# A change to a kernel

A Trainium2 kernel in Tile. Each change is traced through the code before it is run; then its result is given, and at the end why.

## The inputs

From the reference program:

~~~python
D_MODEL = 1024
BATCH = 1
SEQ = 256
DEPTH = 2
N_MIXERS = 2
ATTN_HEADS = 16
ATTN_HEAD_DIM = D_MODEL // ATTN_HEADS
ROT_DIM = ATTN_HEAD_DIM // 4
ROPE_THETA = 500000.0
MOBA_BLOCK = 256
MOBA_TOPK = 3
Q_CHUNK = 64
MLSTM_HEADS = 8
MLSTM_QK_DIM = D_MODEL // (2 * MLSTM_HEADS)
MLSTM_V_DIM = D_MODEL // MLSTM_HEADS
MLSTM_CHUNK = 64
GATE_SOFTCAP = 15.0
MLSTM_IN_WIDTH = 2 * MLSTM_HEADS * MLSTM_QK_DIM + MLSTM_HEADS * MLSTM_V_DIM + D_MODEL + 2 * MLSTM_HEADS
D_FF = ((8 * D_MODEL + 3 * 256 - 1) // (3 * 256)) * 256
RMS_EPS = 1e-6
kernel_name = "hybrid_moba_mlstm_swiglu"
_drawn_inputs = setup_inputs
def setup_inputs(seed: int = 0) -> dict:
    key = jax.random.key(seed)
    ks = jax.random.split(key, 16)
    n_attn = (DEPTH + 1) // 2
    n_mlstm = DEPTH // 2
    out_scale = (2 * DEPTH) ** -0.5
    def dense(k, shape, fan_in, scale=1.0):
        return jax.random.normal(k, shape, jnp.float32) * (scale * fan_in ** -0.5)
    def gain(k, shape):
        return 1.0 + 0.02 * jax.random.normal(k, shape, jnp.float32)
    x = jax.random.normal(ks[0], (BATCH, SEQ, D_MODEL), jnp.float32)
    attn_norm = gain(ks[1], (n_attn, D_MODEL))
    attn_w_qkv = dense(ks[2], (n_attn, D_MODEL, 3 * D_MODEL), D_MODEL)
    attn_w_o = dense(ks[3], (n_attn, D_MODEL, D_MODEL), D_MODEL, out_scale)
    mlstm_norm = gain(ks[4], (n_mlstm, D_MODEL))
    mlstm_w_in = dense(ks[5], (n_mlstm, D_MODEL, MLSTM_IN_WIDTH), D_MODEL)
    i_bias = 0.1 * jax.random.normal(ks[6], (n_mlstm, MLSTM_HEADS), jnp.float32)
    f_bias = (jnp.linspace(3.0, 6.0, MLSTM_HEADS, dtype=jnp.float32)[None, :]
              + 0.1 * jax.random.normal(ks[7], (n_mlstm, MLSTM_HEADS), jnp.float32))
    mlstm_b_gates = jnp.concatenate([i_bias, f_bias], axis=-1)
    mlstm_head_norm = gain(ks[8], (n_mlstm, D_MODEL))
    mlstm_w_out = dense(ks[9], (n_mlstm, D_MODEL, D_MODEL), D_MODEL, out_scale)
    ffn_norm = gain(ks[10], (DEPTH, D_MODEL))
    ffn_w_gate_up = dense(ks[11], (DEPTH, D_MODEL, 2 * D_FF), D_MODEL)
    ffn_w_down = dense(ks[12], (DEPTH, D_FF, D_MODEL), D_FF, out_scale)
    final_norm = gain(ks[13], (D_MODEL,))
    return {"x": x, "attn_norm": attn_norm, "attn_w_qkv": attn_w_qkv, "attn_w_o": attn_w_o,
            "mlstm_norm": mlstm_norm, "mlstm_w_in": mlstm_w_in, "mlstm_b_gates": mlstm_b_gates,
            "mlstm_head_norm": mlstm_head_norm, "mlstm_w_out": mlstm_w_out,
            "ffn_norm": ffn_norm, "ffn_w_gate_up": ffn_w_gate_up, "ffn_w_down": ffn_w_down,
            "final_norm": final_norm}
def setup_inputs(seed=0):
    import zlib
    import numpy as np
    out = dict(_drawn_inputs(seed))
    spreads = {}
    factors = {'attn_norm': 8.0,
     'mlstm_norm': 4.339,
     'mlstm_head_norm': 8.0,
     'ffn_norm': 4.773,
     'final_norm': 2.739}
    for name, (base, spread) in spreads.items():
        noise = np.random.default_rng([zlib.crc32(name.encode()), seed]).standard_normal(out[name].shape)
        drawn = base * np.exp(spread * noise) if base else spread * noise
        out[name] = __import__('jax').numpy.asarray(drawn.astype(out[name].dtype))
    for name, factor in factors.items():
        out[name] = (out[name] * factor).astype(out[name].dtype)
    return out
~~~

## The kernel

This version passes the check below. Parts that the changes do not touch are left out, as marked.

~~~python
from contextlib import ExitStack
from heapq import heappop, heappush
from itertools import islice
import concourse.bass as bass
import concourse.tile as tile
from concourse import mybir
from concourse._compat import with_exitstack
F32 = mybir.dt.float32
F32R = mybir.dt.float32r
BF16 = mybir.dt.bfloat16
AF = mybir.ActivationFunctionType
ALU = mybir.AluOpType
PSUM = bass.MemoryType.PSUM
P = 128
S = 256
NF = 8
NJ = 22
EPS = 1e-6
LOOK = 4
A_LOOK = 4
ORDER = (0, 4, 5, 6, 1, 7, 1)
V1 = 4
WBUFS = 8
RAW = 4
LAG = 6
WARM = 16
A_D1, A_X, A_D2, A_N, A_D3, A_L, A_D4, A_O1, A_O2 = 0.5, 1, 3, 1, 1, 1.5, 0.5, 1, 1
A_O3, A_D5, A_D6, A_E, A_R, A_S, A_S2, A_W = 1, 2, 0, 1, 5, 6, 1.5, 1
A_START, A_STEP, A_T, A_V = 26, 3.0, 8, 14
M_START, M_STEP, M_A, M_B, M_C, M_G2, M_G3 = 32, 5, 1.5, 12, 22, 23, 28
C_COS, C_SIN, C_AMASK, C_ID = 0, 256, 512, 768
C_EMASK, C_TRIU, C_TRIS, C_ID2, C_END = 896, 1152, 1280, 1408, 1416
V_ATTN, V_FFN0, V_MLSTM, V_FFN1, V_HEAD, V_BIAS, V_END = 0, 8, 16, 24, 32, 40, 56
def unit_names():
    def each(name, ids):
        return [(name, i, h) for i in ids for h in range(2)]
    def outer(name):
        return [(name + "*", k, 0) for k in range(NF)]
    def a_units():
        n, v = [], each("av", range(4))
        parts = {0: [v[0:4]], 1: [v[4:4 + V1 // 4], v[4 + V1 // 4:]]}
        for i in ORDER:
            n += parts[i].pop(0) if i < 4 else each("aqk", [i])
        return n
    def ffn(l):
        n = outer(f"gu{l}")
        nd = 0
        for j in range(4, NJ):
            while nd <= j - LAG and j >= 6:
                n.append((f"d{l}", nd // 2, nd % 2))
                nd += 1
            n += each(f"gu{l}", [j])
        return n + [(f"d{l}", i // 2, i % 2) for i in range(nd, NJ)]
    n = outer("aqk") + a_units() + each("ao", range(4)) + ffn(0)
    n += outer("mqk") + each("mv", (0, 1)) + each("mo", (0, 1)) + each("mv", (2, 3)) + each("mo", (2, 3))
    n += each("mout", range(4)) + ffn(1)
    return n
@with_exitstack
def trunk_kernel(ctx: ExitStack, tc: tile.TileContext, x, w, wg, fw, tab, out):
# ... lines 60 to 62 left out
    const = ctx.enter_context(tc.tile_pool(name="const", bufs=1))
    pad_pool = ctx.enter_context(tc.tile_pool(name="pad", bufs=1))
    def pad(pool, n):
        t = pool.tile([P, n], F32, name=f"pad{len(pads)}", bufs=1)
        nc.gpsimd.memset(t[:, 0:1], 0.0)
        pads.append(t)
    pads = []
    pad(pad_pool, 56)
    raw_pool = ctx.enter_context(tc.tile_pool(name="raw", bufs=RAW))
    w_pool = ctx.enter_context(tc.tile_pool(name="wsplit", bufs=WBUFS))
    xp = ctx.enter_context(tc.tile_pool(name="xp", bufs=1))
    sm = ctx.enter_context(tc.tile_pool(name="small", bufs=2))
    ps_pool = ctx.enter_context(tc.tile_pool(name="ps", bufs=4, space=PSUM))
    acc_pool = ctx.enter_context(tc.tile_pool(name="acc", bufs=4, space=PSUM))
    ctx.enter_context(tc.manual_schedule(engines={mybir.EngineType.PE}))
    vector_scalar = {mybir.EngineType.DVE, mybir.EngineType.Activation}
    def ps_tile():
        return ps_pool.tile([P, 512], F32, name="ps", tag="ps")
    def acc_tile():
        return acc_pool.tile([P, 512], F32, name="acc", tag="acc")
    warm = const.tile([P, S], BF16, name="warm")
    nc.gpsimd.memset(warm, 0.0)
    wps = acc_tile()
    for _ in range(WARM):
        nc.tensor.matmul(wps[:, 0:S], lhsT=warm[:, 0:P], rhs=warm, start=True, stop=True)
    dummy = const.tile([P, 1], F32, name="dummy")
# ... lines 89 to 91 left out
    XV = xp.tile([P, V_END + NF * S], F32, name="XV")
    vt = XV[:, 0:V_END]
    X = XV[:, V_END:].rearrange("p (f t) -> p f t", f=NF)
    tab_t = const.tile([P, C_END], F32, name="tab_t")
    raws = []
    split = {}
    def pieces(c):
        return (slice(0, S), slice(S, 1024)) if c == 0 else (slice(0, 1024),)
    def load(upto):
        while len(raws) < min(upto, len(names)):
            c = len(raws)
            raw = raw_pool.tile([P, 1024], F32, name="raw", tag="raw")
# ... lines 104 to 113 left out
    def low(c, sl):
        wh, wl = split[c]
        nc.vector.tensor_sub(wl[:, sl], raws[c][:, sl], wh[:, sl].bitcast(F32))
    def prefetch(upto, lag=0):
        for c in range(len(split), min(upto, len(names))):
            load(c + RAW - 1)
            wh, wl = (w_pool.tile([P, 1024], F32R, name=a, tag=a) for a in ("wh", "wl"))
            split[c] = (wh, wl)
            cuts = (0, S, 512, 1024) if c == 0 else (0, 512, 1024) if c == 1 else (0, 1024)
            for sl in map(slice, cuts, cuts[1:]):
                nc.scalar.copy(wh[:, sl], raws[c][:, sl])
                lows.append((c, sl))
                if len(lows) > lag:
                    low(*lows.pop(0))
                if c < NF and sl.start == 0:
                    n0.feed(c)
        while len(lows) > lag:
            low(*lows.pop(0))
    wlag = [0]
    look = [LOOK]
    def unit(name, i, h):
        c = index[(name, i, h)]
        prefetch(c + 1 + look[0], wlag[0])
        return split[c]
# ... lines 138 to 141 left out
    meancol = const.tile([P, 1], F32, name="meancol")
    nc.gpsimd.memset(meancol, 1.0 / 1024.0)
    mhalf = const.tile([P, 2], F32, name="mhalf")
    nc.gpsimd.memset(mhalf, -0.5)
    def mm(o, lhsT, rhs, start, stop):
        nc.tensor.matmul(o, lhsT=lhsT, rhs=rhs, start=start, stop=stop, skip_group_check=True)
    def mm3(o, a, b, start, stop):
        mm(o, a[0], b[0], start, False)
        mm(o, a[0], b[1], False, False)
        mm(o, a[1], b[0], False, stop)
    class Norm:
        def __init__(self, col):
            self.col = col
            self.h = xp.tile([P, NF, S], F32R, name="xh", tag="xh")
            self.l = xp.tile([P, NF, S], F32R, name="xl", tag="xl")
            self.ssum = None
            self.order = ExitStack()
        def feed(self, f):
            wc = vt[:, self.col + f:self.col + f + 1]
            nc.scalar.activation(self.h[:, f], X[:, f], AF.Copy, scale=wc)
            nc.vector.scalar_tensor_tensor(out=self.l[:, f], in0=X[:, f], scalar=wc,
                                           in1=self.h[:, f].bitcast(F32), op0=ALU.mult, op1=ALU.subtract)
        def square(self, f):
            xs = X[:, f:f + 2].rearrange("p f t -> p (f t)")
            if self.ssum is None:
                self.ssum = sm.tile([P, 512], F32, name="ssum", tag="ssum", bufs=1)
                nc.scalar.activation(self.ssum, xs, AF.Square)
            else:
                sq = sm.tile([P, 512], F32, name="sq", tag="sq")
                nc.scalar.activation(sq, xs, AF.Square)
                nc.gpsimd.tensor_add(self.ssum, self.ssum, sq)
            if f == NF - 2:
                nc.gpsimd.tensor_add(self.ssum[:, 0:S], self.ssum[:, 0:S], self.ssum[:, S:512])
        def mean(self):
            ms = acc_tile()
            for t in range(2):
                mm(ms[:, t:t + 1], self.ssum[:, t * P:(t + 1) * P], meancol, True, True)
            self.r = sm.tile([P, 2], F32, name="r", tag="r")
            nc.vector.tensor_scalar(self.r, ms[:, 0:2], EPS, None, op0=ALU.add)
            nc.gpsimd.tensor_tensor(out=self.r, in0=self.r, in1=mhalf, op=ALU.pow)
        def rows(self):
            pb = acc_tile()
            for t in range(2):
                nc.tensor.transpose(pb[:, t * P:(t + 1) * P], self.r[:, t:t + 1].to_broadcast([P, P]), ident)
            self.R = sm.tile([P, S], F32, name="R", tag="R", bufs=1)
            nc.scalar.copy(self.R, pb[:, 0:S])
        def R2(self):
            return self.R.unsqueeze(1).to_broadcast([P, 2, S])
        def x(self, f):
            return (self.h[:, f], self.l[:, f])
        def xt(self, f, t):
            return (self.h[:, f, t * P:(t + 1) * P], self.l[:, f, t * P:(t + 1) * P])
    def pair_block(name, i, n, bank):
        for k in range(NF):
            if k % 4 == 0:
                u = unit(name, i, k // 4)
            for g in range(2):
                o = (k % 4) * S + g * P
                mm3(bank[:, g * S:(g + 1) * S], (u[0][:, o:o + P], u[1][:, o:o + P]), n.x(k),
                    k == 0 and g == 0, k == NF - 1)
            yield
    def first_block(name, n, hooks={}):
        banks = [ps_tile() for _ in range(4)]
        for k in range(NF):
            u = unit(name + "*", k, 0)
            for i in range(4):
                for g in range(2):
                    o = i * S + g * P
                    mm3(banks[i][:, g * S:(g + 1) * S], (u[0][:, o:o + P], u[1][:, o:o + P]), n.x(k),
                        k == 0 and g == 0, k == NF - 1)
            if k == 0:
                n.order.close()
                for f in range(0, NF, 2):
                    n.square(f)
            if k == (5 if n is n0 else 4):
                n.mean()
            if k == 6:
                n.rows()
            if k in hooks:
                hooks[k]()
        return banks
    def tok_block(name, i0, n, evict, later):
        banks = [acc_tile() for _ in range(2)]
        for k in range(NF):
            if k % 2 == 0:
                u = unit(name, i0 + k // 4, k // 2 % 2)
            for t in range(2):
                wh, wl = (a[:, (k % 2) * 512:(k % 2 + 1) * 512] for a in u)
                mm3(banks[t], n.xt(k, t), (wh, wl), k == 0, k == NF - 1)
                yield
        later(evict, i0 // 2, banks)
    class Stream:
        def __init__(self, *gens):
            self.gens = list(gens)
            self.pos = 0
            self.queue = []
            self.count = 0
        def at(self, pos, f, *args):
            heappush(self.queue, (pos, self.count, f, args))
            self.count += 1
        def later(self, d, f, *args):
            self.at(self.pos + d, f, *args)
        def when(self, pos, ready, f, *args):
            def attempt():
                if ready():
                    f(*args)
                else:
                    self.later(0.5, attempt)
            self.at(pos, attempt)
        def step(self):
            while self.gens:
                ready, gen = self.gens[0]
                if not ready():
                    return False
                self.gens[0] = (always, gen)
                if next(gen, self) is not self:
                    self.pos += 1
                    return True
                self.gens.pop(0)
            return False
        def run(self):
            while self.queue:
                if self.pos < self.queue[0][0] and self.step():
                    continue
                pos, _, f, args = heappop(self.queue)
                self.pos = max(self.pos, pos)
                f(*args)
            while self.step():
                pass
    def always():
        return True
    def out_tiles(acc, u, rhs, first, last, fs=range(NF)):
        for f in fs:
            o = f * P
            mm3(acc[f // 2][:, (f % 2) * S:(f % 2 + 1) * S], (u[0][:, o:o + P], u[1][:, o:o + P]), rhs,
                first and f % 2 == 0, last)
    def out_steps(acc, name, i, src):
        u, rhs = unit(name, i // 2, i % 2), src.pop(i)
        for b in range(4):
            out_tiles(acc, u, rhs, False, False, fs=(2 * b, 2 * b + 1))
            yield
    def out_start(acc, name, src):
        steps = []
        for bs in ((0, 1), (2, 3)):
            acc.extend(acc_tile() for _ in bs)
            for i in range(2):
                if bs[0] == 0:
                    steps.append((unit(name, 0, i), src.pop(i)))
                u, rhs = steps[i]
                for b in bs:
                    out_tiles(acc, u, rhs, i == 0, False, fs=(2 * b, 2 * b + 1))
                    yield
    def residual(acc, b):
        xs = X[:, 2 * b:2 * b + 2].rearrange("p f t -> p (f t)")
        nc.vector.tensor_add(xs, xs, acc[b])
# ... lines 297 to 309 left out
    def tok_tiles(acc, u, h, t, c, last):
        sl, cs = slice(t * P, (t + 1) * P), slice(c * 512, (c + 1) * 512)
        mm3(acc[2 * t + c], (h[0][:, sl], h[1][:, sl]), (u[0][:, cs], u[1][:, cs]), False, last)
    def finish_last(acc, steps, fwb, fp):
        for t in range(2):
            ss = sm.tile([P, 4], F32, name="ss", tag="fss")
            y = fp.tile([P, 1024], F32, name="yout", tag="yout")
            for c in range(2):
# ... lines 318 to 320 left out
                sq = fp.tile([P, 512], F32, name="fsq", tag="fsq")
# ... lines 322 to 327 left out
            for c in range(2):
# ... lines 329 to 334 left out
                nc.sync.dma_start(out=out[t * P:(t + 1) * P, cs], in_=y[:, cs])
    n = n0 = Norm(V_ATTN)
    prefetch(NF - 1)
    banks = first_block("aqk", n)
    gw = const.tile([P, NF, 16], F32, name="gw")
    nc.sync.dma_start(out=gw, in_=wg)
    gws = const.tile([P, NF, 32], F32R, name="gws")
    nc.scalar.copy(gws[:, :, 0:16], gw)
    nc.vector.tensor_sub(gws[:, :, 16:32], gw, gws[:, :, 0:16].bitcast(F32))
    emask = const.tile([P, S], BF16, name="emask")
    nc.gpsimd.tensor_copy(emask, tab_t[:, C_EMASK:C_EMASK + S])
    idb = const.tile([P, P], BF16, name="idb")
# ... lines 347 to 349 left out
    sel = const.tile([P, 8], F32R, name="sel")
    nc.gpsimd.tensor_copy(sel, tab_t[:, C_ID2:C_ID2 + 8])
    AR = const.tile([P, 384], F32R, name="AR")
    nc.gpsimd.memset(AR.bitcast(F32), 0.0)
    def stacks(pool, mv, bufs, ubufs=2, later=None):
        u = pool.tile([P, 1024], F32R, name="u", tag="u", bufs=ubufs)
        nc.scalar.copy(u[:, 0:512], mv)
        st = pool.tile([P, 2, 768], F32R, name="stk", tag="stk", bufs=bufs)
        def rest():
            nc.vector.tensor_sub(u[:, 512:1024], mv, u[:, 0:512].bitcast(F32))
            for hh in range(2):
                r = slice(hh * 64, hh * 64 + 64)
                nc.sync.dma_start(out=st[0:64, hh].bitcast(F32), in_=u[r, 0:768].bitcast(F32))
                nc.sync.dma_start(out=st[64:128, hh, 0:512].bitcast(F32), in_=u[r, 512:1024].bitcast(F32))
                nc.sync.dma_start(out=st[64:128, hh, 512:768].bitcast(F32), in_=u[r, 0:256].bitcast(F32))
        if later is None:
            rest()
        else:
            later(rest)
        return st
    def dots(o, T, a0, na, m0, nm):
        a = T[:, 256 + a0:256 + a0 + na]
        mm(o, a, T[:, m0:m0 + nm], True, False)
        mm(o, a, T[:, 512 + m0:512 + m0 + nm], False, True)
    with ExitStack() as actx:
        ap = actx.enter_context(tc.tile_pool(name="attn", bufs=3))
        ap1 = actx.enter_context(tc.tile_pool(name="attn1", bufs=1))
        Cr = ap1.tile([P, S], F32, name="Cr")
        Sr = ap1.tile([P, S], F32, name="Sr")
# ... lines 379 to 381 left out
        VT = ap1.tile([P, 2, 16, P], F32R, name="VT")
        swap = [8 + i if i < 8 else i - 8 if i < 16 else i for i in range(32)]
        st = {}
        def rotary(hp, bank):
            b3 = bank.rearrange("p (g t) -> p g t", g=2)
            qk = ap.tile([P, 512], F32, name="qk", tag="qk", bufs=2)
            sh = ap.tile([P, 512], F32, name="sh", tag="sh", bufs=2)
            qk3, sh3 = (a.rearrange("p (g t) -> p g t", g=2) for a in (qk, sh))
            nc.vector.stream_shuffle(sh, bank, swap)
            nc.vector.tensor_mul(qk3, b3, Cr.unsqueeze(1).to_broadcast([P, 2, S]))
            nc.gpsimd.tensor_mul(sh3, sh3, Sr.unsqueeze(1).to_broadcast([P, 2, S]))
            nc.gpsimd.tensor_add(qk, qk, sh)
            def stack():
                st[hp] = stacks(ap, qk, 3, later=lambda f: main.later(A_S2, lambda: (f(), stacked.add(hp))))
            main.later(A_S, stack)
        evicted = set()
        stacked = set()
        def v_evict(n0, banks, part=0):
            for t in range(2):
                dst = VT[:, t, n0 * 8:n0 * 8 + 8].rearrange("p (h two) d -> p h (two d)", two=2)
                hi = dst.rearrange("p h (c d) -> p h c d", d=64)[:, :, 0::3]
                src = banks[t].rearrange("p (h two d) -> p h two d", two=2, d=64)
                if part == 0:
                    nc.scalar.activation(hi, src, AF.Copy, scale=n.r[:, t:t + 1])
                    continue
                for o in range(2):
                    nc.vector.scalar_tensor_tensor(out=dst[:, :, 64 + o * 64:128 + o * 64], in0=src[:, :, o],
                                                   scalar=n.r[:, t:t + 1], in1=hi[:, :, o].bitcast(F32),
                                                   op0=ALU.mult, op1=ALU.subtract)
            if part == 0:
                main.later(A_E, v_evict, n0, banks, 1)
            else:
                evicted.add(n0)
        pr = {}
        def scores(h):
            T = st[h // 2][:, h % 2]
            sc = ps_tile()
            dots(sc[:, 0:P], T, 0, P, 0, P)
            dots(sc[:, P:384], T, P, P, 0, S)
            main.later(A_D1, softmax, h, sc)
        def softmax(h, sc):
            mx = sm.tile([P, 2], F32, name="mx", tag="mx", bufs=3)
            ss = sm.tile([P, 2], F32, name="ss", tag="ss", bufs=3)
            pt = ap.tile([P, 384], F32, name="p", tag="p", bufs=5)
            for t, sl, ms in ((1, slice(P, 384), slice(0, S)), (0, slice(0, P), slice(P, S))):
                nc.vector.tensor_tensor_reduce(out=pt[:, sl], in0=sc[:, sl], in1=amask[:, ms], scale=-0.125,
                                               scalar=3.0e38, op0=ALU.add, op1=ALU.min, accum_out=mx[:, t:t + 1])
            main.later(A_X, exps, h, pt, mx, ss)
        def exps(h, pt, mx, ss):
            for t, sl in ((1, slice(P, 384)), (0, slice(0, P))):
                nc.scalar.activation(pt[:, sl], pt[:, sl], AF.Exp, bias=mx[:, t:t + 1], scale=-1.0,
                                     accum_out=ss[:, t:t + 1])
            main.later(A_D2, recip, h, pt, ss)
        def recip(h, pt, ss):
            nc.vector.reciprocal(ss, ss)
            main.later(A_N, normalize, h, pt, ss)
        def normalize(h, pt, ss):
            for t, sl in ((0, slice(0, P)), (1, slice(P, 384))):
                nc.scalar.activation(pt[:, sl], pt[:, sl], AF.Copy, scale=ss[:, t:t + 1])
            pr[h] = pt
        pT = {}
        def transposes(h):
            pt = pr.pop(h)
            tp = ps_tile()
            for i in range(3):
                nc.tensor.transpose(tp[:, i * P:(i + 1) * P], pt[:, i * P:(i + 1) * P], ident)
            main.later(A_D3, halves, h, tp)
        def halves(h, tp):
            ph = ap.tile([P, 384], F32R, name="ph", tag="ph", bufs=3)
            pl = ap.tile([P, 384], F32R, name="pl", tag="pl", bufs=3)
            nc.scalar.copy(ph, tp[:, 0:384])
            main.later(A_L, lows_p, h, tp, ph, pl)
        def lows_p(h, tp, ph, pl):
            pT[h] = (ph, pl)
            nc.vector.tensor_sub(pl, tp[:, 0:384], ph.bitcast(F32))
        ot = {}
        pair = {}
        def values(h):
            hp, hh = h // 2, h % 2
            if hh == 0:
                pair[hp] = ps_tile()
            po = pair[hp]
            c = hh * S
            a = pT.pop(h)
            mm(po[:, c:c + S], VT[:, 0, h], a[0][:, 0:S], True, False)
            mm(po[:, c:c + S], VT[:, 0, h], a[1][:, 0:S], False, False)
            mm(po[:, c + P:c + S], VT[:, 1, h], a[0][:, S:384], False, False)
            mm(po[:, c + P:c + S], VT[:, 1, h], a[1][:, S:384], False, True)
            if hh == 0:
                return
            main.later(A_D4, heads_out, hp, po)
        def heads_out(hp, po):
            o = ap.tile([P, S], F32, name="o", tag="o", bufs=2)
            for hh in range(2):
                r, q = slice(hh * 64, hh * 64 + 64), slice(64 - hh * 64, 128 - hh * 64)
                nc.scalar.copy(o[r, :], po[q, hh * S:(hh + 1) * S])
            main.later(A_O1, out_sum, hp, po, o)
        def out_sum(hp, po, o):
            for hh in range(2):
                r = slice(hh * 64, hh * 64 + 64)
                nc.vector.tensor_add(o[r, :], po[r, hh * S:(hh + 1) * S], o[r, :])
            main.later(A_O2, out_split, hp, o)
        def out_split(hp, o):
            oh = ap.tile([P, S], F32R, name="oh", tag="oh", bufs=4)
            ol = ap.tile([P, S], F32R, name="ol", tag="ol", bufs=4)
            nc.scalar.copy(oh, o)
            main.later(A_O3, out_low, hp, o, oh, ol)
        def out_low(hp, o, oh, ol):
            nc.vector.tensor_sub(ol, o, oh.bitcast(F32))
            ot[hp] = (oh, ol)
        def qk(hp):
            b = ps_tile()
            yield from pair_block("aqk", hp, n, b)
            main.later(A_D5, rotary, hp, b)
        acc = []
        blocks = [tok_block("av", 2 * i, n, v_evict, lambda *a: main.later(A_D6, *a)) for i in range(2)]
        parts = {0: [blocks[0]], 1: [islice(blocks[1], V1), blocks[1]]}
        main = Stream(*[(always, parts[i].pop(0) if i < 4 else qk(i)) for i in ORDER],
                      ((lambda: 0 in ot and 1 in ot), out_start(acc, "ao", ot)), *[((lambda hp=hp: hp in ot), out_steps(acc, "ao", hp, ot)) for hp in range(2, 7)])
        for hp in range(4):
            main.at(A_R * hp, rotary, hp, banks[hp])
        for h in range(16):
            s0 = A_START + A_STEP * h
            main.when(s0, lambda h=h: h // 2 in stacked, scores, h)
            main.when(s0 + A_T, lambda h=h: h in pr, transposes, h)
            main.when(s0 + A_V, lambda h=h: h in pT and h // 8 in evicted, values, h)
        with tc.manual_schedule(engines=vector_scalar):
            wlag[0], look[0] = A_W, A_LOOK
            main.run()
            wlag[0], look[0] = 0, LOOK
            prefetch(len(split))
        n = finish(acc, [(unit("ao", 3, 1), ot.pop(7))], V_FFN0)
    def ffn(l, n, fp, col):
        hid = {}
        last_phase = col is None
        if last_phase:
            fwb = fp.tile([P, 1024], F32, name="fwb", bufs=1)
            nc.sync.dma_start(out=fwb, in_=fw)
        def post(j, bank):
            t = fp.tile([P, 512], F32, name="tgu", tag="tgu", bufs=2)
            nc.vector.tensor_mul(t.rearrange("p (g t) -> p g t", g=2), bank.rearrange("p (g t) -> p g t", g=2),
                                 n.R2())
            s = fp.tile([P, S], F32, name="sil", tag="sil", bufs=2)
            nc.scalar.activation(s, t[:, 0:S], AF.Silu)
            hd = fp.tile([P, S], F32, name="hd", tag="hd", bufs=2)
            nc.vector.tensor_mul(hd, s, t[:, S:512])
            hh = fp.tile([P, S], F32R, name="hh", tag="hh", bufs=7)
            hl = fp.tile([P, S], F32R, name="hl", tag="hl", bufs=7)
            nc.scalar.copy(hh, hd)
            nc.vector.tensor_sub(hl, hd, hh.bitcast(F32))
            hid[j] = (hh, hl)
        banks = first_block(f"gu{l}", n)
        for j in range(4):
            post(j, banks[j])
        acc = []
        def down(j):
            u = unit(f"d{l}", j // 2, j % 2)
            if not acc:
                acc.extend(acc_tile() for _ in range(4))
                if last_phase:
                    for b in range(4):
                        t, c = b // 2, b % 2
                        for i in range(4):
                            nc.tensor.matmul(acc[b][:, i * P:(i + 1) * P], lhsT=X[:, 4 * c + i, t * P:(t + 1) * P],
                                             rhs=ident, start=i == 0, stop=False, is_transpose=True,
                                             skip_group_check=True)
            if last_phase:
                for b in range(4):
                    tok_tiles(acc, u, hid[j], b // 2, b % 2, False)
                hid.pop(j)
            else:
                out_tiles(acc, u, hid.pop(j), j == 0, False)
        nd = 0
        for j in range(4, NJ):
            while nd <= j - LAG and j >= 6:
                down(nd)
                nd += 1
            b = ps_tile() if j > 4 else acc_tile()
            for _ in pair_block(f"gu{l}", j, n, b):
                pass
            post(j, b)
        last = (NJ - 2, NJ - 1) if last_phase else (NJ - 1,)
        while nd < last[0]:
            down(nd)
            nd += 1
        steps = [(unit(f"d{l}", j // 2, j % 2), hid.pop(j)) for j in last]
        if last_phase:
            return finish_last(acc, steps, fwb, fp)
        return finish(acc, steps, col)
    with tc.tile_pool(name="ffn0", bufs=2) as fp:
        n = ffn(0, n, fp, V_MLSTM)
    with ExitStack() as mctx:
        mp = mctx.enter_context(tc.tile_pool(name="ml", bufs=2))
        m1 = mctx.enter_context(tc.tile_pool(name="ml1", bufs=1))
        pad(m1, 48)
        VV = m1.tile([P, 2, 8, 258], F32R, name="VV")
        nc.gpsimd.memset(VV[:, :, :, 128:129].bitcast(F32), 1.0)
        nc.gpsimd.memset(VV[:, :, :, 257:258].bitcast(F32), 0.0)
        og = m1.tile([P, 2, 1024], F32, name="og")
        graw = m1.tile([32, S], F32, name="graw", tag="rows")
        def gates_0():
            gp = acc_tile()
            for k in range(NF):
                for i in range(2):
                    mm(gp[0:32, 0:S], gws[:, k], n.x(k)[i], k == 0 and i == 0, k == NF - 1 and i == 1)
            nc.scalar.copy(graw, gp[0:32, 0:S])
        G = m1.tile([P, 2, 16], F32, name="G")
        logf = m1.tile([P, 2, 8], F32, name="logf")
        bias = m1.tile([P, 3, 8], F32, name="bias")
        em = m1.tile([P, 2, 8], F32, name="em")
        def gates_1():
# ... lines 593 to 604 left out
            e = m1.tile([P, 2, 8], F32, name="ge")
            nc.vector.scalar_tensor_tensor(out=e, in0=gf, scalar=-1.0, in1=gf, op0=ALU.mult, op1=ALU.max)
            nc.scalar.activation(e, e, AF.Exp, scale=-1.0)
            d = m1.tile([P, 2, 8], F32, name="gd")
            z = m1.tile([P, 2, 8], F32, name="gz")
# ... lines 610 to 612 left out
            z2 = m1.tile([P, 2, 8], F32, name="gz2")
            nc.vector.tensor_mul(z2, z, z)
            p = m1.tile([P, 2, 8], F32, name="gpoly")
# ... lines 616 to 622 left out
        banks = first_block("mqk", n, {4: gates_0, 6: gates_1})
        mst = {}
        for hp in range(4):
            qkt = m1.tile([P, 512], F32, name=f"mqk{hp}")
            nc.vector.tensor_mul(qkt.rearrange("p (g t) -> p g t", g=2),
                                 banks[hp].rearrange("p (g t) -> p g t", g=2), n.R2())
            mst[hp] = qkt
        def v_evict2(i, banks):
            for t in range(2):
                src = banks[t].rearrange("p (h d) -> p h d", d=P)
                vh = VV[:, t, 4 * i:4 * i + 4, 0:P]
                vl = VV[:, t, 4 * i:4 * i + 4, 129:257]
                nc.scalar.activation(vh, src, AF.Copy, scale=n.r[:, t:t + 1])
                nc.vector.scalar_tensor_tensor(out=vl, in0=src, scalar=n.r[:, t:t + 1], in1=vh.bitcast(F32),
                                               op0=ALU.mult, op1=ALU.subtract)
        zrow = m1.tile([8, S], F32, name="zrow")
        nc.gpsimd.memset(zrow, 0.0)
        mrow = m1.tile([8, S], F32, name="mrow")
        frow = m1.tile([8, S], F32, name="frow")
        def gates_2():
# ... lines 643 to 651 left out
            rows = m1.tile([8, 512], F32, name="rows", tag="rows")
# ... lines 653 to 662 left out
        def gates_3():
            mp_ = ps_tile()
            for t in range(2):
                nc.tensor.transpose(mp_[:, t * 8:(t + 1) * 8], mrow[:, t * P:(t + 1) * P], ident[0:8, 0:8])
            nc.scalar.activation(em.rearrange("p a b -> p (a b)"), mp_[:, 0:16], AF.Exp, scale=-2.0)
        pmat = {}
        def heads_e(h):
            ep = ps_tile()
            mm(ep[:, 0:384], sel[:, h:h + 1].to_broadcast([P, P]), AR, True, False)
            mm(ep[:, 0:S], idb, emask, False, True)
            E = mp.tile([P, 384], F32, name="E", tag="E", bufs=2)
            for i, b in enumerate((1, 0, 2)):
                nc.scalar.activation(E[:, i * P:(i + 1) * P], ep[:, i * P:(i + 1) * P], AF.Exp,
                                     bias=bias[:, b, h:h + 1])
            pmat[h] = E
        def heads_a(h):
            E = pmat[h]
            T = mst[h // 2][:, h % 2]
            sp = ps_tile()
            dots(sp[:, P:384], T, 0, P, 0, S)
            dots(sp[:, 0:P], T, P, P, P, P)
            nc.vector.scalar_tensor_tensor(out=E, in0=sp[:, 0:384], scalar=0.125, in1=E, op0=ALU.mult, op1=ALU.mult)
            ph = mp.tile([P, 384], F32R, name="mph", tag="mph", bufs=3)
            pl = mp.tile([P, 384], F32R, name="mpl", tag="mpl", bufs=3)
            nc.scalar.copy(ph, E)
            nc.vector.tensor_sub(pl, E, ph.bitcast(F32))
            pmat[h] = (ph, pl)
        ym = {}
        hpre = {}
        def heads_b(h, t):
            if t == 0:
                hpre[h] = (mp.tile([P, 2, 144], F32, name="hpre", tag="hpre", bufs=2)[:, :, 0:129],
                           sm.tile([P, 8], F32, name="hsc", tag="hsc", bufs=3))
            ph, pl = pmat[h]
            hp_, sc = hpre[h]
            sq = mp.tile([P, P], F32, name="hsq", tag="hsq", bufs=1)
# ... lines 699 to 713 left out
            y = mp.tile([P, 2, P], F32, name="y", tag="y", bufs=3)
# ... lines 715 to 719 left out
        def heads_c(h):
            y = ym.pop(h)
            tp = ps_tile()
            for t in range(2):
                nc.tensor.transpose(tp[:, t * P:(t + 1) * P], y[:, t], ident)
            yh = mp.tile([P, S], F32R, name="yh", tag="yh", bufs=5)
            yl = mp.tile([P, S], F32R, name="yl", tag="yl", bufs=5)
            hn = vt[:, V_HEAD + h:V_HEAD + h + 1]
            nc.scalar.activation(yh, tp[:, 0:S], AF.Copy, scale=hn)
            nc.vector.scalar_tensor_tensor(out=yl, in0=tp[:, 0:S], scalar=hn, in1=yh.bitcast(F32), op0=ALU.mult,
                                           op1=ALU.subtract)
            yt[h] = (yh, yl)
        def o_evict(i, banks):
            rh = sm.tile([P, 2], F32, name="rh", tag="rh")
            nc.vector.tensor_scalar(rh, n.r, 0.5, None, op0=ALU.mult)
            for t in range(2):
                o = og[:, t, i * 512:(i + 1) * 512]
                nc.scalar.activation(o, banks[t], AF.Tanh, scale=rh[:, t:t + 1])
                nc.vector.tensor_scalar(o, o, 0.5, 0.5, op0=ALU.mult, op1=ALU.add)
        acc = []
        main = Stream((always, tok_block("mv", 0, n, v_evict2, lambda *a: main.later(0, *a))), (always, tok_block("mo", 0, n, o_evict, lambda *a: main.later(0, *a))),
                      (always, tok_block("mv", 2, n, v_evict2, lambda *a: main.later(0, *a))), (always, tok_block("mo", 2, n, o_evict, lambda *a: main.later(0, *a))),
                      ((lambda: 0 in yt and 1 in yt), out_start(acc, "mout", yt)), *[((lambda h=h: h in yt), out_steps(acc, "mout", h, yt)) for h in range(2, 7)])
        def m_stacks(hp):
            mst[hp] = stacks(mp, mst[hp], 2, 1)
        main.at(M_G2, gates_2)
        main.at(M_G3, gates_3)
        for hp in range(4):
# ... lines 748 to 758 left out
    with tc.tile_pool(name="ffn1", bufs=2) as fp:
        ffn(1, n, fp, None)
def _tables():
# ... lines 762 to 776 left out
    t[:, C_EMASK:C_EMASK + S] = np.tile(np.where(i <= j, 0.0, -30000.0), (1, 2))
# ... lines 778 to 783 left out
def _chunks(d):
    import numpy as np
    def cols(a, c0, c1):
        return a[:, c0:c1].reshape(8, P, c1 - c0).transpose(1, 0, 2)
    def pair(a, ca, cb, h):
        u = np.stack([cols(a, ca, ca + P), cols(a, cb, cb + P)], axis=2)
        return u[:, 4 * h:4 * h + 4].reshape(P, 1024)
    def wide(a, c0, i, h):
        k = (i % 2) * 4 + h * 2
        return cols(a, c0 + (i // 2) * 512, c0 + (i // 2) * 512 + 512)[:, k:k + 2].reshape(P, 1024)
    def rows(a, i, h):
        return a[(2 * i + h) * P:(2 * i + h + 1) * P]
    wq, wo = d["attn_w_qkv"][0], d["attn_w_o"][0]
    wi, wu = d["mlstm_w_in"][0], d["mlstm_w_out"][0]
    out = []
    pairs = {"aqk": (wq, 1024, 0), "mqk": (wi, 0, 512)}
    for l in range(2):
        pairs[f"gu{l}"] = (d["ffn_w_gate_up"][l], 0, 2816)
    for n, i, h in unit_names():
        if n.endswith("*"):
            a, ca, cb = pairs[n[:-1]]
            c = np.stack([a[i * P:(i + 1) * P, c0:c0 + 512].reshape(P, 4, P) for c0 in (ca, cb)], axis=2)
            c = c.reshape(P, 1024)
        elif n in pairs:
# ... lines 808 to 823 left out
def kernel(**inputs):
# ... lines 825 to 828 left out
    def col(v):
        return v.reshape(8, P).T
# ... lines 831 to 843 left out
    args = [nc.dram_tensor(k, v.shape, mybir.dt.from_np(v.dtype), kind="ExternalInput").ap()
            for k, v in arrays.items()]
    args.append(nc.dram_tensor("out", (S, 1024), F32, kind="ExternalOutput").ap())
# ... lines 847 to 851 left out
~~~

## The check

Each version is built for the chip and then run in the instruction-level simulator with its race detector on. The run must end, and the outputs must be finite and agree with the reference within bounds. A version can fail by a data race, a semaphore race, a deadlock, NaN or inf, wrong values, a read of memory that it has not written, or a refusal by the build. The simulator fills memory that was never written with NaN and refuses most reads of bytes that still belong to an earlier tile. Tile gives a tile its slot at its first write; tiles of one tag take their slots in the order in which the code first writes them, while other ready work may be reordered; a deadlock over slots is found when the kernel is built.

## Change 1, to the kernel above

~~~diff
--- before.py
+++ after.py
@@ -18,15 +18,12 @@
 EPS = 1e-6
 LOOK = 4
 A_LOOK = 4
-ORDER = (0, 4, 5, 6, 1, 7, 1)
-V1 = 4
 WBUFS = 8
 RAW = 4
 LAG = 6
 WARM = 16
-A_D1, A_X, A_D2, A_N, A_D3, A_L, A_D4, A_O1, A_O2 = 0.5, 1, 3, 1, 1, 1.5, 0.5, 1, 1
-A_O3, A_D5, A_D6, A_E, A_R, A_S, A_S2, A_W = 1, 2, 0, 1, 5, 6, 1.5, 1
-A_START, A_STEP, A_T, A_V = 26, 3.0, 8, 14
+A_PAIR = (9, 18, 27, 36, 48, 57, 65, 73)
+A_U, A_T, A_V, A_W = -4, 6, 12, 1
 M_START, M_STEP, M_A, M_B, M_C, M_G2, M_G3 = 32, 5, 1.5, 12, 22, 23, 28
 C_COS, C_SIN, C_AMASK, C_ID = 0, 256, 512, 768
 C_EMASK, C_TRIU, C_TRIS, C_ID2, C_END = 896, 1152, 1280, 1408, 1416
@@ -36,12 +33,6 @@
         return [(name, i, h) for i in ids for h in range(2)]
     def outer(name):
         return [(name + "*", k, 0) for k in range(NF)]
-    def a_units():
-        n, v = [], each("av", range(4))
-        parts = {0: [v[0:4]], 1: [v[4:4 + V1 // 4], v[4 + V1 // 4:]]}
-        for i in ORDER:
-            n += parts[i].pop(0) if i < 4 else each("aqk", [i])
-        return n
     def ffn(l):
         n = outer(f"gu{l}")
         nd = 0
@@ -51,7 +42,8 @@
                 nd += 1
             n += each(f"gu{l}", [j])
         return n + [(f"d{l}", i // 2, i % 2) for i in range(nd, NJ)]
-    n = outer("aqk") + a_units() + each("ao", range(4)) + ffn(0)
+    n = outer("aqkv") + each("aqk", [2]) + each("av", [2]) + each("aqk", [3]) + each("av", [3])
+    n += each("aqk", range(4, 8)) + each("ao", range(4)) + ffn(0)
     n += outer("mqk") + each("mv", (0, 1)) + each("mo", (0, 1)) + each("mv", (2, 3)) + each("mo", (2, 3))
     n += each("mout", range(4)) + ffn(1)
     return n
@@ -200,15 +192,17 @@
                 mm3(bank[:, g * S:(g + 1) * S], (u[0][:, o:o + P], u[1][:, o:o + P]), n.x(k),
                     k == 0 and g == 0, k == NF - 1)
             yield
-    def first_block(name, n, hooks={}):
+    def first_block(name, n, hooks={}, pairs=4):
         banks = [ps_tile() for _ in range(4)]
         for k in range(NF):
             u = unit(name + "*", k, 0)
-            for i in range(4):
+            for i in range(pairs):
                 for g in range(2):
                     o = i * S + g * P
                     mm3(banks[i][:, g * S:(g + 1) * S], (u[0][:, o:o + P], u[1][:, o:o + P]), n.x(k),
                         k == 0 and g == 0, k == NF - 1)
+            for t in range(4 - pairs):
+                mm3(banks[pairs + t], n.xt(k, t), (u[0][:, 512:1024], u[1][:, 512:1024]), k == 0, k == NF - 1)
             if k == 0:
                 n.order.close()
                 for f in range(0, NF, 2):
@@ -335,7 +329,7 @@
                 nc.sync.dma_start(out=out[t * P:(t + 1) * P, cs], in_=y[:, cs])
     n = n0 = Norm(V_ATTN)
     prefetch(NF - 1)
-    banks = first_block("aqk", n)
+    banks = first_block("aqkv", n, pairs=2)
     gw = const.tile([P, NF, 16], F32, name="gw")
     nc.sync.dma_start(out=gw, in_=wg)
     gws = const.tile([P, NF, 32], F32R, name="gws")
@@ -381,60 +375,68 @@
         pad(ap1, 16)
         VT = ap1.tile([P, 2, 16, P], F32R, name="VT")
         swap = [8 + i if i < 8 else i - 8 if i < 16 else i for i in range(32)]
-        st = {}
+        rq = {}
         def rotary(hp, bank):
             b3 = bank.rearrange("p (g t) -> p g t", g=2)
-            qk = ap.tile([P, 512], F32, name="qk", tag="qk", bufs=2)
+            qk = ap.tile([P, 512], F32, name="qk", tag="qk", bufs=3)
             sh = ap.tile([P, 512], F32, name="sh", tag="sh", bufs=2)
             qk3, sh3 = (a.rearrange("p (g t) -> p g t", g=2) for a in (qk, sh))
             nc.vector.stream_shuffle(sh, bank, swap)
             nc.vector.tensor_mul(qk3, b3, Cr.unsqueeze(1).to_broadcast([P, 2, S]))
             nc.gpsimd.tensor_mul(sh3, sh3, Sr.unsqueeze(1).to_broadcast([P, 2, S]))
             nc.gpsimd.tensor_add(qk, qk, sh)
-            def stack():
-                st[hp] = stacks(ap, qk, 3, later=lambda f: main.later(A_S2, lambda: (f(), stacked.add(hp))))
-            main.later(A_S, stack)
+            rq[hp] = qk
+        us = {}
+        def split_qk(hp):
+            qk = rq.pop(hp)
+            u = ap.tile([P, 1024], F32R, name="u", tag="u", bufs=3)
+            nc.scalar.copy(u[:, 0:512], qk)
+            def low_u():
+                nc.vector.tensor_sub(u[:, 512:1024], qk, u[:, 0:512].bitcast(F32))
+                us[hp] = u
+            main.later(1.5, low_u)
         evicted = set()
-        stacked = set()
-        def v_evict(n0, banks, part=0):
-            for t in range(2):
-                dst = VT[:, t, n0 * 8:n0 * 8 + 8].rearrange("p (h two) d -> p h (two d)", two=2)
-                hi = dst.rearrange("p h (c d) -> p h c d", d=64)[:, :, 0::3]
-                src = banks[t].rearrange("p (h two d) -> p h two d", two=2, d=64)
+        def v_evict(i, banks, part=0):
+            for t in range(2):
+                dst = VT[:, t, i * 8:i * 8 + 8]
+                src = banks[t].rearrange("p (h d) -> p h d", d=64)
                 if part == 0:
-                    nc.scalar.activation(hi, src, AF.Copy, scale=n.r[:, t:t + 1])
-                    continue
-                for o in range(2):
-                    nc.vector.scalar_tensor_tensor(out=dst[:, :, 64 + o * 64:128 + o * 64], in0=src[:, :, o],
-                                                   scalar=n.r[:, t:t + 1], in1=hi[:, :, o].bitcast(F32),
-                                                   op0=ALU.mult, op1=ALU.subtract)
+                    nc.scalar.activation(dst[:, :, 0:64], src, AF.Copy, scale=n.r[:, t:t + 1])
+                else:
+                    nc.vector.scalar_tensor_tensor(out=dst[:, :, 64:128], in0=src, scalar=n.r[:, t:t + 1],
+                                                   in1=dst[:, :, 0:64].bitcast(F32), op0=ALU.mult, op1=ALU.subtract)
             if part == 0:
-                main.later(A_E, v_evict, n0, banks, 1)
+                main.later(1, v_evict, i, banks, 1)
             else:
-                evicted.add(n0)
-        pr = {}
-        def scores(h):
-            T = st[h // 2][:, h % 2]
-            sc = ps_tile()
-            dots(sc[:, 0:P], T, 0, P, 0, P)
-            dots(sc[:, P:384], T, P, P, 0, S)
-            main.later(A_D1, softmax, h, sc)
+                evicted.add(i)
+        def scores(hp):
+            u = us.pop(hp)
+            sc = [ps_tile() for _ in range(2)]
+            for o, a0, nm in ((0, 0, P), (P, P, S)):
+                for i, (al, ml) in enumerate(((0, 0), (0, 1), (1, 0))):
+                    for hh in range(2):
+                        r = slice(hh * 64, hh * 64 + 64)
+                        mm(sc[hh][:, o:o + nm], u[r, al * 512 + S + a0:al * 512 + S + a0 + P],
+                           u[r, ml * 512:ml * 512 + nm], i == 0, i == 2)
+            for hh in range(2):
+                main.later(0.5 + hh, softmax, 2 * hp + hh, sc[hh])
         def softmax(h, sc):
             mx = sm.tile([P, 2], F32, name="mx", tag="mx", bufs=3)
             ss = sm.tile([P, 2], F32, name="ss", tag="ss", bufs=3)
-            pt = ap.tile([P, 384], F32, name="p", tag="p", bufs=5)
+            pt = ap.tile([P, 384], F32, name="p", tag="p", bufs=4)
             for t, sl, ms in ((1, slice(P, 384), slice(0, S)), (0, slice(0, P), slice(P, S))):
                 nc.vector.tensor_tensor_reduce(out=pt[:, sl], in0=sc[:, sl], in1=amask[:, ms], scale=-0.125,
                                                scalar=3.0e38, op0=ALU.add, op1=ALU.min, accum_out=mx[:, t:t + 1])
-            main.later(A_X, exps, h, pt, mx, ss)
+            main.later(1, exps, h, pt, mx, ss)
         def exps(h, pt, mx, ss):
             for t, sl in ((1, slice(P, 384)), (0, slice(0, P))):
                 nc.scalar.activation(pt[:, sl], pt[:, sl], AF.Exp, bias=mx[:, t:t + 1], scale=-1.0,
                                      accum_out=ss[:, t:t + 1])
-            main.later(A_D2, recip, h, pt, ss)
+            main.later(1.5, recip, h, pt, ss)
         def recip(h, pt, ss):
             nc.vector.reciprocal(ss, ss)
-            main.later(A_N, normalize, h, pt, ss)
+            main.later(0.5, normalize, h, pt, ss)
+        pr = {}
         def normalize(h, pt, ss):
             for t, sl in ((0, slice(0, P)), (1, slice(P, 384))):
                 nc.scalar.activation(pt[:, sl], pt[:, sl], AF.Copy, scale=ss[:, t:t + 1])
@@ -445,66 +447,53 @@
             tp = ps_tile()
             for i in range(3):
                 nc.tensor.transpose(tp[:, i * P:(i + 1) * P], pt[:, i * P:(i + 1) * P], ident)
-            main.later(A_D3, halves, h, tp)
+            main.later(1, halves, h, tp)
         def halves(h, tp):
-            ph = ap.tile([P, 384], F32R, name="ph", tag="ph", bufs=3)
-            pl = ap.tile([P, 384], F32R, name="pl", tag="pl", bufs=3)
+            ph = ap.tile([P, 384], F32R, name="ph", tag="ph", bufs=4)
+            pl = ap.tile([P, 384], F32R, name="pl", tag="pl", bufs=4)
             nc.scalar.copy(ph, tp[:, 0:384])
-            main.later(A_L, lows_p, h, tp, ph, pl)
-        def lows_p(h, tp, ph, pl):
-            pT[h] = (ph, pl)
-            nc.vector.tensor_sub(pl, tp[:, 0:384], ph.bitcast(F32))
+            def low_p():
+                nc.vector.tensor_sub(pl, tp[:, 0:384], ph.bitcast(F32))
+                pT[h] = (ph, pl)
+            main.later(1, low_p)
         ot = {}
-        pair = {}
-        def values(h):
-            hp, hh = h // 2, h % 2
-            if hh == 0:
-                pair[hp] = ps_tile()
-            po = pair[hp]
-            c = hh * S
-            a = pT.pop(h)
-            mm(po[:, c:c + S], VT[:, 0, h], a[0][:, 0:S], True, False)
-            mm(po[:, c:c + S], VT[:, 0, h], a[1][:, 0:S], False, False)
-            mm(po[:, c + P:c + S], VT[:, 1, h], a[0][:, S:384], False, False)
-            mm(po[:, c + P:c + S], VT[:, 1, h], a[1][:, S:384], False, True)
-            if hh == 0:
-                return
-            main.later(A_D4, heads_out, hp, po)
-        def heads_out(hp, po):
-            o = ap.tile([P, S], F32, name="o", tag="o", bufs=2)
+        def values(hp):
+            po = ps_tile()
             for hh in range(2):
-                r, q = slice(hh * 64, hh * 64 + 64), slice(64 - hh * 64, 128 - hh * 64)
-                nc.scalar.copy(o[r, :], po[q, hh * S:(hh + 1) * S])
-            main.later(A_O1, out_sum, hp, po, o)
-        def out_sum(hp, po, o):
-            for hh in range(2):
-                r = slice(hh * 64, hh * 64 + 64)
-                nc.vector.tensor_add(o[r, :], po[r, hh * S:(hh + 1) * S], o[r, :])
-            main.later(A_O2, out_split, hp, o)
-        def out_split(hp, o):
-            oh = ap.tile([P, S], F32R, name="oh", tag="oh", bufs=4)
-            ol = ap.tile([P, S], F32R, name="ol", tag="ol", bufs=4)
-            nc.scalar.copy(oh, o)
-            main.later(A_O3, out_low, hp, o, oh, ol)
-        def out_low(hp, o, oh, ol):
-            nc.vector.tensor_sub(ol, o, oh.bitcast(F32))
-            ot[hp] = (oh, ol)
+                p = pT.pop(2 * hp + hh)
+                for s, c, q in ((0, 0, 0), (1, S, P)):
+                    for i, (vl, pl) in enumerate(((0, 0), (0, 1), (1, 0))):
+                        mm(po[0:64, hh * S + q:hh * S + S], VT[:, s, 2 * hp + hh, vl * 64:vl * 64 + 64],
+                           p[pl][:, c:c + S - q], hh == 0 and s == 0 and i == 0, s == 1 and i == 2)
+            oh = ap.tile([P, S], F32R, name="oh", tag="oh", bufs=8)
+            ol = ap.tile([P, S], F32R, name="ol", tag="ol", bufs=8)
+            parts = [(slice(hh * 64, hh * 64 + 64), po[0:64, hh * S:hh * S + S]) for hh in range(2)]
+            def high_o():
+                for r, o in parts:
+                    nc.scalar.copy(oh[r], o)
+            def low_o():
+                for r, o in parts:
+                    nc.vector.tensor_sub(ol[r], o, oh[r].bitcast(F32))
+                ot[hp] = (oh, ol)
+            main.later(1, high_o)
+            main.later(2, low_o)
         def qk(hp):
             b = ps_tile()
             yield from pair_block("aqk", hp, n, b)
-            main.later(A_D5, rotary, hp, b)
+            main.later(1, rotary, hp, b)
         acc = []
-        blocks = [tok_block("av", 2 * i, n, v_evict, lambda *a: main.later(A_D6, *a)) for i in range(2)]
-        parts = {0: [blocks[0]], 1: [islice(blocks[1], V1), blocks[1]]}
-        main = Stream(*[(always, parts[i].pop(0) if i < 4 else qk(i)) for i in ORDER],
+        vb = tok_block("av", 2, n, lambda _, b: v_evict(1, b), lambda *a: main.later(0, *a))
+        main = Stream(*[(always, g) for g in (qk(2), islice(vb, 8), qk(3), vb, qk(4), qk(5), qk(6), qk(7))],
                       ((lambda: 0 in ot and 1 in ot), out_start(acc, "ao", ot)), *[((lambda hp=hp: hp in ot), out_steps(acc, "ao", hp, ot)) for hp in range(2, 7)])
-        for hp in range(4):
-            main.at(A_R * hp, rotary, hp, banks[hp])
-        for h in range(16):
-            s0 = A_START + A_STEP * h
-            main.when(s0, lambda h=h: h // 2 in stacked, scores, h)
-            main.when(s0 + A_T, lambda h=h: h in pr, transposes, h)
-            main.when(s0 + A_V, lambda h=h: h in pT and h // 8 in evicted, values, h)
+        for hp in range(2):
+            main.at(0, rotary, hp, banks[hp])
+        main.at(0.5, v_evict, 0, banks[2:4])
+        for hp, s0 in enumerate(A_PAIR):
+            main.when(s0 + A_U, lambda hp=hp: hp in rq, split_qk, hp)
+            main.when(s0, lambda hp=hp: hp in us, scores, hp)
+            for hh in range(2):
+                main.when(s0 + A_T + hh, lambda h=2 * hp + hh: h in pr, transposes, 2 * hp + hh)
+            main.when(s0 + A_V, lambda hp=hp: 2 * hp in pT and 2 * hp + 1 in pT and hp // 4 in evicted, values, hp)
         with tc.manual_schedule(engines=vector_scalar):
             wlag[0], look[0] = A_W, A_LOOK
             main.run()
@@ -800,7 +789,10 @@
     for l in range(2):
         pairs[f"gu{l}"] = (d["ffn_w_gate_up"][l], 0, 2816)
     for n, i, h in unit_names():
-        if n.endswith("*"):
+        if n == "aqkv*":
+            r = wq[i * P:(i + 1) * P]
+            c = np.concatenate([r[:, c0:c0 + P] for c0 in (1024, 0, 1152, 128)] + [r[:, 2048:2560]], axis=1)
+        elif n.endswith("*"):
             a, ca, cb = pairs[n[:-1]]
             c = np.stack([a[i * P:(i + 1) * P, c0:c0 + 512].reshape(P, 4, P) for c0 in (ca, cb)], axis=2)
             c = c.reshape(P, 1024)
~~~

### Trace

1. Hunks in order.
- Constants: `ORDER`, `V1` and the `A_D*`/`A_S*` family go; `A_PAIR`, `A_U, A_T, A_V, A_W` arrive.
- `unit_names`: `a_units` goes; the order is aqkv* (8), aqk 2, av 2, aqk 3, av 3, aqk 4-7, ao.
- `first_block`: `pairs` parameter; two banks may hold V by token.
- Call: `first_block("aqkv", n, pairs=2)`.
- `rotary`, `split_qk`, `v_evict`: tag `qk` to 3, tag `u` at 3, VT as high 0:64, low 64:128; stacks no longer used here.
- `scores`: two `ps` tiles, K=64 matmuls from partitions 0 and 64.
- softmax chain: `p` to 4 buffers, new delays.
- `halves`, `values`: `ph`/`pl` to 4, `oh`/`ol` to 8, the output taken from `po[0:64]`.
- Stream and event list: per pair.
- `_chunks`: a new aqkv branch.

2. Does the unit count and order match consumption? Old attention count: 8+8+8 = 24 before ao. New: 8+2+2+2+2+8 = 24. The stream is `(qk(2), islice(vb, 8), qk(3), vb, qk(4), ...)`. `tok_block("av", 2, ...)` yields twice per k, so eight yields cover k=0..3, units ("av",2,0) and ("av",2,1); the rest take i0+k//4 = 3. This is the order of the names. Unit c prefetches to c+5, so chunk c+4 reuses the slot of c-4, whose PE readers were emitted already. Closed by `i0 + k // 4` as used in `unit(name, i0 + k // 4, k // 2 % 2)`.

3. Is the aqkv chunk laid out as read? The concatenation is K0 (1024), Q0 (0), K1 (1152), Q1 (128), then 2048:2560, width 4·128+512 = 1024. `o = i * S + g * P` reads K at g=0 and Q at g=1, as the generic branch stacks (ca=1024 first). V is read at 512:1024. The new test precedes `elif n.endswith("*")`, so `pairs["aqkv"]` is never looked up. The av and aqk branches for later units are partly left out; their names and indices keep their old meaning.

4. First-block accumulation: banks 2 and 3 each get `k == 0` start over a full 512-column bank, and stop at k=7. Each is one group of its own. `n.xt(k, t)` gives 128 tokens, so rows are tokens t. Sound.

5. V eviction. `dst = VT[:, t, i*8:i*8+8]`, the source is [P, 8, 64]. Part 0 writes 0:64 and part 1 writes 64:128, so every byte of VT that `values` reads is written. Heads 0-7 come from `banks[2:4]`, heads 8-15 from `v_evict(1, b)`. `values` waits for `hp // 4 in evicted`, which maps pairs 0-3 to 0 and 4-7 to 1. `n.r` was set by `mean` at k=5. Closed.

6. Does `scores` violate the row-tile rule? Matmuls for hh=0 use rows 0-63, for hh=1 rows 64-127; these may run at once. The Trainium skill, on PSUM, says different row tiles must not write one bank concurrently. Here `sc = [ps_tile() for _ in range(2)]` and each [P,512] fp32 tile is one whole bank. hh=0 always writes `sc[0]`, hh=1 always `sc[1]`. Both lhsT and rhs start at the same partition r, 0 or 64, which are legal tile rows. Closed by separate banks.

7. Are the score values right? u holds K high 0:256, Q high 256:512, lows 512 later. lhsT is `al*512+S+a0`, queries a0..a0+127; rhs is `ml*512` for nm keys. Terms: Qh·Kh, Qh·Kl, Ql·Kh. Group o=0 finishes before o=128 starts, and the second start clears bits only, not data. The softmax reads 0:128 and 128:384 as before. Sound.

8. `values` flags. Start only at hh=0, s=0, i=0: it clears the bank's bits on quadrants 0 and 1. hh=1's first matmul has no start, but its columns 256:512 have clear bits, so it overwrites. For s=1, q=128: out columns hh·256+128..+256, rhs 256:384 (c=256, S-q=128), accumulating on set bits. The transposed layout is keys 0-127 by queries 0-255, then keys 128-255 by queries 128-255; this matches. VT gives high·high, high·low, low·high. Closed.

9. Are the shifted operands legal? `nc.scalar.copy(oh[r], o)` reads PSUM 0:64 and writes 64:128; the old `heads_out` shifted in the same way. `tensor_sub(ol[r], o, oh[r])` has one PSUM input at 0 and one SBUF input at 64. The VectorE page's refusal and hang rules concern two SBUF inputs in different quadrants; here there is one, and at most one PSUM input. Start partitions are 0 or 64. Both halves of `oh` and `ol` are written before `ot[hp]` is set. Closed.

10. Slots of `ps` (4), by hand. Start: four banks; rotary 0 and 1 at pos 0 read two, v_evict at 0.5 and 2 reads the others; qk(2)'s first write comes after both rotaries are emitted. Pair 0: scores at 9 with qk2's bank unread, 3 live. The softmaxes run at 10 and 11, exps at 11 and 12, recips at 13 and 14, normalizes at 14 and 15, transposes at 15 and 16, low_p at 17 and 18, values at 21, low_o at 23. Pair 1 scores at 18: qk3, one tp, two sc = 4.

11. Middle trip: at 48, values(3) and scores(4) join qk5's bank: 4. The next step writes qk6's bank as the fifth before any reader is emitted. Is there a cycle? The next DVE consumer is `softmax` for h=8 (48.5), depending only on score matmuls issued earlier; its `p`, `mx` slots are free since pair 3's transposes were at 42, 43. So PE waits and is released. At 57: qk6, one tp, qk7, then two sc = 5. The following DVE work is low_p of the earlier transpose and rotary 6, both fed by earlier PE work. At 65: qk7, two tp, two sc = 5; low_p of h=10 and rotary 7 follow in the same way. No reader stands behind a DVE or ACT instruction that needs a later matmul. Closed.

12. Last trip: scores(7) at 73 needs split 7 at 69 and low_u near 71; rotary 7 was at 65. Transposes come at 79 and 80, values at 85. At 73: two tp, two sc = 4. `out_start` begins at 64 with pairs 0 and 1 long in `ot`; `acc` tiles of vb were read by 33. `ot.pop(7)` follows `main.run()`, which drains the queue.

13. Other tags. `qk` 3: live at most two or three (rotary 3 at 25 comes after low_u of pair 2, queued at 24.5). `u` 3: at most two. `p` 4: one pair is transposed before the next softmaxes. `ph`/`pl` 4: pair 5's values at 69, pair 6's halves at 72. `oh`/`ol` 8: one per pair, no reuse. Removed stacks free 18 KiB per partition against smaller growth, so space is not at risk. The stacks DMAs went together with `stacked`; `us` replaces it.

14. Weighing: no fault followed from any step. The riskiest new accesses are the fifth `ps` tile, closed by the softmax, low_p and rotary readers that depend only on earlier PE work, and the row-tile scores, closed by one bank per head. A residual doubt is a builder rule on the mixed start partitions in `low_o`. The forecast is a pass.

Verdict before the run: it passes the check (chance of passing: 87 in 100).

### Result

The version passed the check. It also gave the right result on a Trainium2 chip.

## Why change 1 passed

A near version deadlocked:

~~~text
DeadlockException: Deadlock detected!
Tile raw_1363 (needed by I-1364, InstDMACopy from kernel.py::101) is waiting for a slot of tag 'raw' (without tag= or offset=, a tile's tag is its name) of pool 'raw' (bufs=4); all of that tag's slots are held by raw_1127, raw_1181, raw_1261, raw_1315.
Tile oh_1257 (needed by I-1276, InstTensorCopy from kernel.py::262) is waiting for a slot of tag 'oh' (without tag= or offset=, a tile's tag is its name) of pool 'attn' (bufs=4); all of that tag's slots are held by oh_1057, oh_681, oh_805, oh_940.
If the tiles on a line above must be live at the same time, raise bufs= for their tag or give some of them another tag.
[cut]
~~~

From that version to this one:

~~~diff
--- before.py
+++ after.py
@@ -460,16 +460,21 @@
         def values(hp):
             po = ps_tile()
-            p = [pT.pop(2 * hp + hh) for hh in range(2)]
-            for s, c, q in ((0, 0, 0), (1, S, P)):
-                for i, (vl, pl) in enumerate(((0, 0), (0, 1), (1, 0))):
-                    for hh in range(2):
-                        mm(po[hh * 64:hh * 64 + 64, q:S], VT[:, s, 2 * hp + hh, vl * 64:vl * 64 + 64],
-                           p[hh][pl][:, c:c + S - q], s == 0 and i == 0, s == 1 and i == 2)
-            oh = ap.tile([P, S], F32R, name="oh", tag="oh", bufs=4)
-            ol = ap.tile([P, S], F32R, name="ol", tag="ol", bufs=4)
-            main.later(1, nc.scalar.copy, oh, po[:, 0:S])
+            for hh in range(2):
+                p = pT.pop(2 * hp + hh)
+                for s, c, q in ((0, 0, 0), (1, S, P)):
+                    for i, (vl, pl) in enumerate(((0, 0), (0, 1), (1, 0))):
+                        mm(po[0:64, hh * S + q:hh * S + S], VT[:, s, 2 * hp + hh, vl * 64:vl * 64 + 64],
+                           p[pl][:, c:c + S - q], hh == 0 and s == 0 and i == 0, s == 1 and i == 2)
+            oh = ap.tile([P, S], F32R, name="oh", tag="oh", bufs=8)
+            ol = ap.tile([P, S], F32R, name="ol", tag="ol", bufs=8)
+            parts = [(slice(hh * 64, hh * 64 + 64), po[0:64, hh * S:hh * S + S]) for hh in range(2)]
+            def high_o():
+                for r, o in parts:
+                    nc.scalar.copy(oh[r], o)
             def low_o():
-                nc.vector.tensor_sub(ol, po[:, 0:S], oh.bitcast(F32))
+                for r, o in parts:
+                    nc.vector.tensor_sub(ol[r], o, oh[r].bitcast(F32))
                 ot[hp] = (oh, ol)
+            main.later(1, high_o)
             main.later(2, low_o)
         def qk(hp):
~~~

The easiest place to break is the `oh`/`ol` pair made in `values`. Each stays held until the output projection reads it, and `out_start` stands after `qk(7)` in the stream, at position 64. By then `values` has run for pairs 0 to 4 (21, 30, 39, 48, 60), so a fifth pair is written before the first is read. With `bufs=8` and eight pairs, no slot is reused.

The near version had `bufs=4`. Its message shows an `oh` tile waiting while four others hold every slot; by the order of writes these are likely pair 4 behind pairs 0 to 3. The cycle is likely this. Pair 4's `oh` copy (position 61) stands in the fixed Activation order before `normalize` of head 10 (62). `transposes` of head 10 (63) needs that result and stands on the PE before `out_start` (64), whose matmuls alone begin to free slots. The waiting `raw` tile is likely a consequence, since weight copies queue behind the same Activation instruction.

The deciding rule, that a first write waits for a free slot of its tag, comes from the message and the check's text. The same diff also rewrites the `po` layout, but the message names the slots.

The trace in hindsight. The forecast was right. Step 13 decided it with "`oh`/`ol` 8: one per pair, no reuse", which is true for eight pairs, though it did not show what four slots would do. Step 14 ranked the fifth `ps` tile and the row-tile scores as riskiest; the near message names neither. One number in step 12 is off by one: `v_evict` for vb runs at 33 and its second part reads the `acc` tiles at 34, not 33, which is still far before 64. The pass with the chip run settles the doubt about mixed start partitions in `low_o`, and the slot counts for `ps`, `qk`, `u` and `p` on the built schedule. Step 3 rested partly on the left-out branches of `_chunks` for the later units, as it said.

To carry over. When a manually ordered schedule moves the consumer of a tile behind other work, count how many tiles of its tag are written before the first is read, and check whether the blocked write stands ahead of something that consumer's engine needs.
